# A change to a kernel

A Trainium2 kernel in raw Bass for eight cores. Each change is traced through the code before it is run; then its result is given, and at the end why.

## The inputs

From the reference program:

~~~python
D_MODEL = 1024
BATCH = 1
SEQ = 256
DEPTH = 1
PLE_DIM = 256
MOBA_HEADS = 8
MOBA_HEAD_DIM = 64
MOBA_BLOCK = 256
MOBA_TOPK = 3
MOBA_Q_CHUNK = 32
ROPE_THETA = 500000.0
PARTIAL_ROT = MOBA_HEAD_DIM // 4
MOBA_W = MOBA_HEADS * MOBA_HEAD_DIM
MLA_HEADS = 8
MLA_Q_LORA = 512
MLA_KV_LORA = 256
MLA_NOPE = 64
MLA_ROPE = 32
MLA_V = 64
MLA_QK = MLA_NOPE + MLA_ROPE
MLA_ROPE_THETA = 10000.0
ATTN_Q_BLOCK = 128
PEER_HEADS = 8
PEER_N_KEYS = 128
PEER_N_EXPERTS = PEER_N_KEYS * PEER_N_KEYS
PEER_KEY_DIM = 256
PEER_TOPK = 16
PEER_TOKEN_CHUNK = 128
N_BRANCH = 2
IN_SPLITS = [MOBA_W, 2 * MOBA_W, 3 * MOBA_W, 3 * MOBA_W + MLA_Q_LORA,
             3 * MOBA_W + MLA_Q_LORA + MLA_KV_LORA,
             3 * MOBA_W + MLA_Q_LORA + MLA_KV_LORA + MLA_ROPE,
             3 * MOBA_W + MLA_Q_LORA + MLA_KV_LORA + MLA_ROPE + D_MODEL]
IN_COLS = 3 * MOBA_W + MLA_Q_LORA + MLA_KV_LORA + MLA_ROPE + N_BRANCH * D_MODEL
DEEPNORM_ALPHA = (2.0 * DEPTH) ** 0.25
NEG_INF = -1e30
def setup_inputs(seed: int = 0) -> dict:
    key = jax.random.key(seed)
    ks = jax.random.split(key, 24)
    f32 = jnp.float32
    L, D = DEPTH, D_MODEL
    def nrm(k, shape, scale):
        return jax.random.normal(k, shape, f32) * scale
    return {
        "x": nrm(ks[0], (BATCH, SEQ, D), 1.0),
        "p": nrm(ks[1], (DEPTH, BATCH, SEQ, PLE_DIM), 1.0),
        "w_in": nrm(ks[2], (L, D, IN_COLS), D ** -0.5),
        "b_gates": nrm(ks[3], (L, N_BRANCH, D), 0.02),
        "mla_q_norm": 1.0 + nrm(ks[4], (L, MLA_Q_LORA), 0.02),
        "w_q_up": nrm(ks[5], (L, MLA_Q_LORA, MLA_HEADS * MLA_QK), MLA_Q_LORA ** -0.5),
        "mla_kv_norm": 1.0 + nrm(ks[6], (L, MLA_KV_LORA), 0.02),
        "w_kv_up": nrm(ks[7], (L, MLA_KV_LORA, MLA_HEADS * (MLA_NOPE + MLA_V)), MLA_KV_LORA ** -0.5),
        "w_branch_moba": nrm(ks[8], (L, MOBA_W, D), MOBA_W ** -0.5),
        "w_branch_mla": nrm(ks[9], (L, MLA_HEADS * MLA_V, D), (MLA_HEADS * MLA_V) ** -0.5),
        "w_out": nrm(ks[10], (L, D, D), D ** -0.5 * DEEPNORM_BETA),
        "ln1_g": 1.0 + nrm(ks[11], (L, D), 0.02),
        "ln1_b": nrm(ks[12], (L, D), 0.02),
        "peer_w_q": nrm(ks[13], (L, D, PEER_HEADS * PEER_KEY_DIM), D ** -0.5),
        "peer_sub_keys": nrm(ks[14], (L, PEER_HEADS, 2, PEER_N_KEYS, PEER_KEY_DIM // 2), (PEER_KEY_DIM // 2) ** -0.5),
        "peer_u": nrm(ks[15], (L, PEER_N_EXPERTS, D), D ** -0.5),
        "peer_v": nrm(ks[16], (L, PEER_N_EXPERTS, D), DEEPNORM_BETA),
        "w_ple_proj": nrm(ks[17], (L, PLE_DIM, D), PLE_DIM ** -0.5 * DEEPNORM_BETA),
        "w_ple_gate": nrm(ks[18], (L, D, D), D ** -0.5),
        "b_ple_gate": nrm(ks[19], (L, D), 0.02),
        "ln2_g": 1.0 + nrm(ks[20], (L, D), 0.02),
        "ln2_b": nrm(ks[21], (L, D), 0.02),
    }
def setup_inputs(seed=0):
    import zlib
    import numpy as np
    out = dict(_drawn_inputs(seed))
    spreads = {}
    factors = {'b_gates': 8.0,
     'mla_q_norm': 7.383,
     'mla_kv_norm': 5.68,
     'b_ple_gate': 30.446,
     'ln2_g': 8.792,
     'ln2_b': 8.126}
    for name, (base, spread) in spreads.items():
        noise = np.random.default_rng([zlib.crc32(name.encode()), seed]).standard_normal(out[name].shape)
        drawn = base * np.exp(spread * noise) if base else spread * noise
        out[name] = __import__('jax').numpy.asarray(drawn.astype(out[name].dtype))
    for name, factor in factors.items():
        out[name] = (out[name] * factor).astype(out[name].dtype)
    return out
~~~

## The kernel

This version passes the check below. Parts that the changes do not touch are left out, as marked.

~~~python
from contextlib import ExitStack
import numpy as np
import concourse.bass as bass
from concourse import mybir
CORES = 8
P = 128
D = 1024
T = 256
NT = T // P
KD = D // P
TC = T // CORES
Q = P // TC
DQ = D // Q
KQ = DQ // P
H = 8
DH = 64
ROT = DH // 4
QLORA, KVLORA, ROPE = 512, 256, 32
DQK = DH + ROPE
W = H * DH
Q0, K0, V0, CQ0, CKV0 = 0, W, 2 * W, 3 * W, 3 * W + QLORA
GATE0 = CKV0 + KVLORA + ROPE
CKR = KVLORA + ROPE
KL, KK, KW = QLORA // P, KVLORA // P, W // P
PH, NK, DKH, TK = 8, 128, 128, 16
HP = 2 * PH
HQ = HP // Q
PLE = 256
KP = PLE // P
EXPERTS = NK * NK
WARM, WARM_FROM = 3, 24
GATHERS = PH * TK // Q
SLOTS = 8
EXPERTS_FROM = (0, TK // 2, TK)
PLE_EARLY = 3
WE = 4
HALVES = 2
HC = DQ // HALVES
PROJ_BANKS = (2, 6)
ROUTE_BANKS = ((4, 5, 6), (0, 1, 3))
ALPHA = 2.0 ** 0.25
LN_EPS, RMS_EPS = 1e-5, 1e-6
NEG = -1e30
LOWEST = -3.0e38
F32 = mybir.dt.float32
U32 = mybir.dt.uint32
ALU = mybir.AluOpType
ACT = mybir.ActivationFunctionType
AX_X = mybir.AxisListType.X
C_ID, C_TOK, C_IOTA, C_POS, C_ROPE = 0, P, P + TC, P + TC + TK, P + TC + TK + 1
ROPE_W = 2 * ROT + 2 * ROPE
OWN = NT
C_QN = C_ROPE + (NT + 1) * ROPE_W
C_KVN = C_QN + KL
C_P = C_KVN + KK
C_COLS = C_P + KP * TC
R_GATE, R_LN1, R_PLE, R_LN2 = 0, 2, 4, 5
ROWS = 7
R_POS, R_SEL = ROWS * DQ, ROWS * DQ + T
ROW_CHUNKS = R_SEL // 512
KB = 1024
class Steps:
    def __init__(self, sem):
        self.sem = sem
        self.n = 0
    def done(self, ins):
        ins.then_inc(self.sem, 1)
        self.n += 1
    def wait(self, eng):
        eng.wait_ge(self.sem, self.n)
def memory(nc):
    m = {}
    base = -(-nc.sbuf_base // 32) * 32
    def put(name, shape, off, dt=F32):
        m[name] = nc.alloc_sbuf_tensor_at(name, shape, dt, offset=base + off)
        return off + -(-int(np.prod(shape[1:])) * 4 // 32) * 32
# ... lines 77 to 94 left out
    put("w_ple_gate", [P, KD, D], d)
    for s in range(SLOTS):
        half = SLOTS // 2
        put(f"uv{s}", [P, 2 * D], (b if s < half else a) + s % half * 2 * D * 4)
    o = put("consts", [P, C_COLS], d + 32 * KB)
# ... lines 100 to 168 left out
WIDE = ("w_k", "w_q", "w_v", "w_cq", "w_gate0", "w_gate1", "w_br", "w_out", "pwq0", "pwq1")
BLOCKS = ("w_ple_gate", "w_ple_proj")
GAP = 1024
PIECES = {"head": 2, "rows4": 1, "consts": 1, "w_k": 2, "w_q": 1, "w_v": 2, "w_cq": 1, "w_kv_up": 1, "w_q_up": 1,
          "w_gate0": 1, "w_gate1": 1, "w_br": 2, "w_out": 4, "subk": 1, "pwq0": 4, "pwq1": 4, "w_ple_gate": KD,
          "w_ple_proj": HALVES * KP}
SIGNALS = (
# ... lines 176 to 184 left out
def rope(nc, dve, dv, src, dst, tmp, table, heads, rot, done):
    half = rot // 2
    cos = table[:, 0:rot].unsqueeze(1).to_broadcast([P, heads, rot])
    sin = table[:, rot:2 * rot].unsqueeze(1).to_broadcast([P, heads, rot])
    a, b = (tmp[:, i, 0:heads * rot].rearrange("p (h d) -> p h d", d=rot) for i in range(2))
    dv.done(nc.vector.tensor_tensor(a, src, cos, ALU.mult))
    dv.done(nc.vector.tensor_tensor(b[:, :, 0:half], src[:, :, half:rot], sin[:, :, 0:half], ALU.mult))
    dv.done(nc.vector.tensor_tensor(b[:, :, half:rot], src[:, :, 0:half], sin[:, :, half:rot], ALU.mult))
    dv.wait(dve)
    done.done(nc.vector.tensor_tensor(dst, a, b, ALU.add))
    done.wait(dve)
def program(nc, io):
# ... lines 197 to 209 left out
    with ExitStack() as ctx:
        ps = [ctx.enter_context(nc.psum_tensor(f"bank{b}", [P, 512], F32)) for b in range(8)]
        s = {n: ctx.enter_context(nc.semaphore(n)) for n in SIGNALS}
        loaded = {n: [ctx.enter_context(nc.semaphore(f"{n}_piece{i}_in")) for i in range(count)] for n, count in PIECES.items()}
        uv_in = [ctx.enter_context(nc.semaphore(f"uv_slot{i}_in")) for i in range(SLOTS)]
        block = ctx.enter_context(nc.Block())
        def tile(bank, c, a, b):
            return ps[bank][c * TC:(c + 1) * TC, a:b]
        def cut(x, c):
            return x[:, c * TC:(c + 1) * TC]
        def arrived(eng, name, k=0):
            steps = m[name].shape[1] // PIECES[name]
            if k % steps == 0:
                eng.wait_ge(loaded[name][k // steps], 16)
        @block.sync
        def _(sp):
            def load(name, pieces=None):
                steps = m[name].shape[1] // PIECES[name]
                for i in range(PIECES[name]) if pieces is None else pieces:
                    k = slice(i * steps, (i + 1) * steps)
                    sp.dma_start(m[name][:, k], io[name][:, k]).then_inc(loaded[name][i], 16)
# ... lines 231 to 251 left out
        def _(pool):
            def gather(dst, table, index, arrived):
                pool.indirect_dma_start(out=dst, out_offset=None, in_=table, in_offset=bass.IndirectOffsetOnAxis(ap=index, axis=0)
                                        ).then_inc(arrived, 16)
            for g in range(GATHERS):
                if g in EXPERTS_FROM:
                    pool.wait_ge(s["experts_ready"], EXPERTS_FROM.index(g) + 1)
                if g >= SLOTS:
                    pool.wait_ge(s["values_done"], g - SLOTS + 1)
                else:
                    pool.wait_ge(s["pq_full"], g // (SLOTS // 2) + 1)
                gather(m[f"uv{g % SLOTS}"][:], io["uv"], m["expert"][:, g:g + 1], uv_in[g % SLOTS])
            for k in range(PLE_EARLY, KD):
                pool.dma_start(m["w_ple_gate"][:, k], io["w_ple_gate"][:, k]).then_inc(loaded["w_ple_gate"][k], 16)
# ... lines 266 to 268 left out
        def _(pe):
            def all_tokens(name, bank, full):
                cols = m[name].shape[2]
                for k in range(KD):
                    arrived(pe, name, k)
                    for n in range(NT):
                        last = nc.tensor.matmul(ps[bank + n][:, 0:cols], m["xT"][:, k, n * P:(n + 1) * P],
                                                m[name][:, k, :], start=(k == 0), stop=(k == KD - 1))
                last.then_inc(full, 1)
            def quartered(bank, at, cols, stationary, name, first=True, begin=0, steps=None, between=None):
                steps = m[name].shape[1] if steps is None else steps
                for k in range(steps):
                    arrived(pe, name, begin + k)
                    for c in range(Q):
                        last = nc.tensor.matmul(tile(bank, c, at, at + cols), stationary(k),
                                                m[name][:, begin + k, c * cols:(c + 1) * cols],
                                                start=(first and k == 0), stop=(k == steps - 1))
                    if between and k < steps - 1:
                        between(k)
                return last
            def turn(bank, at, x, width=P):
                return nc.tensor.transpose(ps[bank][0:width, at:at + P], x, ident)
# ... lines 291 to 410 left out
            def repeat(c):
                nc.tensor.matmul(ps[(2, 7)[c // 2]][:, c % 2 * DQ:(c % 2 + 1) * DQ], m["select"][:, c].rearrange("p j t -> p (j t)"),
                                 m["h"][:], start=True, stop=True).then_inc(s["hrep_full"], 1)
# ... lines 414 to 435 left out
            def keep_warm(cols):
                nc.tensor.matmul(ps[3][:, 256:256 + cols], ident, m["h_rep"][:, 0:cols], start=True, stop=True)
            for g in range(GATHERS):
                pe.wait_ge(s["diag_ready"], g + 1)
                for c in range(Q):
                    last = nc.tensor.matmul(tile(7, c, 0, DQ), m["w_diag"][:, g % WE, :],
                                            m[f"uv{g % SLOTS}"][:, D + c * DQ:D + (c + 1) * DQ],
                                            start=(g == 0), stop=(g == GATHERS - 1))
                last.then_inc(s["values_done"], 1)
# ... lines 445 to 473 left out
            def copy(dst, src):
                return nc.scalar.activation(dst, src, ACT.Copy)
            def spread(i, z, centred, var_part, var_full, std_ready):
                nc.scalar.activation(warm[:, 0:1], ident[:, 0:1], ACT.Sqrt)
                act.wait_ge(centred, 1)
                nc.scalar.activation(m["squared"][:], z, ACT.Square, accum_out=squares[:, i:i + 1]).then_inc(var_part, 1)
                act.wait_ge(var_full, 1)
                nc.scalar.activation(root[:, i:i + 1], ps[0][:, 2:3], ACT.Sqrt, bias=ln_eps).then_inc(std_ready, 1)
# ... lines 482 to 543 left out
            copy(m["mergedT"][:].rearrange("p i t -> p (i t)"), ps[6][:, 0:DQ]).then_inc(s["mergedT_ready"], 1)
            spread(0, m["z"][:], s["centred"], s["var_part"], s["var_full"], s["std_ready"])
            act.wait_ge(s["hT_full"], 1)
            copy(m["hT"][:].rearrange("p i t -> p (i t)"), ps[1][:, 0:DQ]).then_inc(s["hT_ready"], 1)
            for e, (pq, turned, _) in enumerate(ROUTE_BANKS):
                two = slice(2 * e, 2 * e + 2)
                act.wait_ge(s["pq_full"], e + 1)
                copy(m["pq"][:, two, :].rearrange("p i d -> p (i d)"), ps[pq][:, 0:2 * DKH]).then_inc(s["pq_ready"], 1)
                act.wait_ge(s["pqT_full"], e + 1)
                copy(m["pqT"][:, two, :].rearrange("p i d -> p (i d)"), ps[turned][:, 0:2 * P]).then_inc(s["pqT_ready"], 1)
                act.wait_ge(s["hrep_full"], 2 * e + 2)
                copy(m["h_rep"][:, e * 512:(e + 1) * 512], ps[(2, 7)[e]][:, :]).then_inc(s["hrep_ready"], 1)
            act.wait_ge(s["gate_in"], 1)
            for e in range(2):
                last = nc.scalar.activation(m["ex"][:, e, :], m["best"][:, e, :], ACT.Exp, bias=nbest[:, e:e + 1],
                                            accum_out=total[:, e:e + 1])
            last.then_inc(s["gate_exp"], 1)
            for g in range(GATHERS):
                act.wait_ge(s["dot_ready"], g + 1)
                nc.scalar.activation(m["act_gelu"][:, g:g + 1], m["act"][:, g:g + 1], ACT.Gelu).then_inc(s["gelu_ready"], 1)
            nc.scalar.activation(warm[:, 1:2], ident[:, 0:1], ACT.Sigmoid)
            act.wait_ge(s["rT_full"], 1)
            copy(m["rT"][:, 0, :], ps[1][:, 0:P]).then_inc(s["rT_even"], 1)
            act.wait_ge(s["logits_full"], 1)
            nc.scalar.activation(m["ple"][:], ps[4][:, 0:DQ], ACT.Sigmoid).then_inc(s["ple_sig"], 1)
            nc.scalar.activation(warm[:, 0:1], ident[:, 0:1], ACT.Sqrt)
            for i in range(HALVES):
                half = slice(i * HC, (i + 1) * HC)
                act.wait_ge(s["mean2_part"], i + 1)
                nc.scalar.activation(m["squared"][:, half], m["z2"][:, half], ACT.Square,
                                     accum_out=squares2[:, i:i + 1]).then_inc(s["var2_part"], 1)
            act.wait_ge(s["bias2_ready"], 1)
            act.wait_ge(s["var2_full"], 1)
            nc.scalar.activation(root[:, 1:2], ps[3][:, 0:1], ACT.Sqrt, bias=var_bias).then_inc(s["std2_ready"], 1)
        @block.vector
        def _(dve):
            dv = Steps(s["dve_step"])
            ckv_ready, k_roped, q_roped, qm_roped = (Steps(x) for x in (s["ckv_ready"], s["k_roped"], s["q_roped"], s["qm_roped"]))
            def table(which, rot):
                o = C_ROPE + which * ROPE_W + (0 if rot == ROT else 2 * ROT)
                return m["consts"][:, o:o + 2 * rot]
            def scale_and_shift(i, z, gain, std_ready, out, done):
                dv.done(nc.vector.tensor_tensor(out, z, rows[:, gain, :], ALU.mult))
                dve.wait_ge(std_ready, 1)
                dv.done(nc.vector.reciprocal(root[:, i:i + 1], root[:, i:i + 1]))
                dv.wait(dve)
                nc.vector.scalar_tensor_tensor(out=out, in0=out, scalar=root[:, i:i + 1], in1=rows[:, gain + 1, :],
                                               op0=ALU.mult, op1=ALU.add).then_inc(done, 1)
            nc.vector.memset(rms_eps, RMS_EPS)
            nc.vector.memset(ln_eps, LN_EPS)
            for name in ("qz", "qnz", "qrT"):
                nc.vector.memset(m[name][:], 0.0)
            nc.vector.memset(m["krT"][:], 0.0).then_inc(s["zeroed"], 1)
            arrived(dve, "consts")
            nc.vector.tensor_copy(m["select"][:], ident.rearrange("p (c t) -> p c t", c=Q).unsqueeze(2).to_broadcast([P, Q, Q, TC]))
            nc.vector.tensor_scalar(m["avg"][:].rearrange("p (j t) -> p j t", j=Q), tok.unsqueeze(1).to_broadcast([P, Q, TC]),
                                    1.0 / D, None, ALU.mult)
            dve.wait_ge(s["rows_ready"], ROW_CHUNKS)
            nc.vector.tensor_scalar(m["mask"][:], ps[3 + ROW_CHUNKS][:, R_POS % 512:R_POS % 512 + T],
                                    m["consts"][:, C_POS:C_POS + 1], NEG, ALU.is_gt, ALU.mult).then_inc(s["consts_made"], 1)
            dve.wait_ge(s["ckv_root"], 1)
            dv.done(nc.vector.reciprocal(rs, rs))
            dv.wait(dve)
            for n in range(NT):
                dv.done(nc.vector.tensor_scalar(m["ckv"][:, n, 0:KVLORA], ps[n][:, 0:KVLORA], rs[:, n:n + 1], None, ALU.mult))
                rope(nc, dve, dv, ps[n][:, KVLORA:CKR].unsqueeze(1), m["ckv"][:, n, KVLORA:CKR].unsqueeze(1), m["rope_tmp"],
                     table(n, ROPE), 1, ROPE, ckv_ready)
            for n in range(NT):
                dve.wait_ge(s["k_copied"], n + 1)
                x = m["k"][:, n, :].rearrange("p (h d) -> p h d", d=DH)[:, :, 0:ROT]
                rope(nc, dve, dv, x, x, m["rope_tmp"], table(n, ROT), H, ROT, k_roped)
            dve.wait_ge(s["ckvT_full"], 1)
            nc.vector.tensor_tensor(m["ckvT"][:], ps[0][:, :].rearrange("p (k t) -> p k t", t=T),
                                    m["consts"][:, C_KVN:C_KVN + KK].unsqueeze(2).to_broadcast([P, KK, T]),
                                    ALU.mult).then_inc(s["ckvT_ready"], 1)
            dve.wait_ge(s["q_copied"], 1)
            x = m["q"][:].rearrange("p (h d) -> p h d", d=DH)[:, :, 0:ROT]
            rope(nc, dve, dv, x, x, m["rope_tmp"], table(OWN, ROT), 2, ROT, q_roped)
            dve.wait_ge(s["cq_root"], 1)
            dv.done(nc.vector.reciprocal(cq_rs, cq_rs))
            dve.wait_ge(s["cqT_full"], 1)
            nc.vector.tensor_tensor(m["cqT"][:].rearrange("p (c t) -> p c t", c=Q),
                                    ps[7][:, P:2 * P].rearrange("p (c t) -> p c t", c=Q),
                                    m["consts"][:, C_QN:C_QN + KL].unsqueeze(2).to_broadcast([P, KL, TC]),
                                    ALU.mult).then_inc(s["cqT_ready"], 1)
            dv.wait(dve)
            dve.wait_ge(s["qup_full"], 1)
            qm_roped.done(nc.vector.tensor_scalar(m["qm"][:], ps[7][:, 2 * P:2 * P + 2 * DQK], cq_rs, None, ALU.mult))
            qm_roped.wait(dve)
            x = m["qm"][:, P:2 * DQK].rearrange("p (e d) -> p e d", e=2)
            rope(nc, dve, dv, x, x, m["rope_tmp"], table(OWN, ROPE), 2, ROPE, qm_roped)
            for i in range(4):
                b, e = divmod(i, 2)
                dve.wait_ge(s["scores_full"], b + 1)
                dv.done(nc.vector.tensor_tensor_reduce(
                    out=m["probs"][:, i, :], in0=ps[4 + b][:, e * T:(e + 1) * T], in1=m["mask"][:],
                    scale=(DH ** -0.5, DQK ** -0.5)[b], scalar=LOWEST, op0=ALU.add, op1=ALU.max, accum_out=mx[:, i:i + 1]))
                dv.wait(dve)
                nc.vector.tensor_scalar(nmx[:, i:i + 1], mx[:, i:i + 1], -1.0, None, ALU.mult).then_inc(s["nmax_ready"], 1)
            dve.wait_ge(s["gate_full"], 1)
            nc.vector.tensor_tensor(m["sig"][:, 0, :], ps[2][:, 0:DQ], rows[:, R_GATE, :], ALU.add).then_inc(s["gate_biased"], 1)
            dve.wait_ge(s["probs_ready"], 4)
            dv.done(nc.vector.reciprocal(rden, den))
            dv.wait(dve)
            for b in range(2):
                dve.wait_ge(s["y_full"], b + 1)
                for e in range(2):
                    i = 2 * b + e
                    nc.vector.tensor_scalar(m["y"][:, b, e * DH:(e + 1) * DH], ps[b][:, e * DH:(e + 1) * DH],
                                            rden[:, i:i + 1], None, ALU.mult).then_inc(s["y_ready"], 1)
            dve.wait_ge(s["gate_full"], 2)
            nc.vector.tensor_tensor(m["sig"][:, 1, :], ps[3][:, 0:DQ], rows[:, R_GATE + 1, :], ALU.add).then_inc(s["gate_biased"], 1)
            for b in range(2):
                dve.wait_ge(s["sig_ready"], b + 1)
                dve.wait_ge(s["branch_full"], b + 1)
                dv.done(nc.vector.tensor_tensor(m["sig"][:, b, :], ps[4 + b][:, 0:DQ], m["sig"][:, b, :], ALU.mult))
            dv.wait(dve)
            nc.vector.tensor_tensor(m["z"][:], m["sig"][:, 0, :], m["sig"][:, 1, :], ALU.add).then_inc(s["merged_ready"], 1)
            dve.wait_ge(s["mix_full"], 1)
            nc.vector.scalar_tensor_tensor(out=m["z"][:], in0=m["x_own"][:], scalar=ALPHA, in1=ps[7][:, 0:DQ], op0=ALU.mult,
                                           op1=ALU.add, accum_out=sums[:, 0:1]).then_inc(s["mean_part"], 1)
            dve.wait_ge(s["mean_full"], 1)
            nc.vector.tensor_scalar(m["z"][:], m["z"][:], ps[0][:, 0:1], None, ALU.subtract).then_inc(s["centred"], 1)
            dve.wait_ge(s["centred"], 1)
            scale_and_shift(0, m["z"][:], R_LN1, s["std_ready"], m["h"][:], s["h_ready"])
            def top16(pairs):
                for src, _, vals, _ in pairs:
                    dv.done(nc.vector.max(vals[:, 0:8], src))
                dv.wait(dve)
                for src, rest, vals, idx in pairs:
                    dv.done(nc.vector.match_replace(rest, vals[:, 0:8], src, LOWEST))
                    dv.done(nc.vector.max_index(idx[:, 0:8], vals[:, 0:8], src))
                dv.wait(dve)
                for _, rest, vals, _ in pairs:
                    dv.done(nc.vector.max(vals[:, 8:16], rest))
                dv.wait(dve)
                for _, rest, vals, idx in pairs:
                    dv.done(nc.vector.max_index(idx[:, 8:16], vals[:, 8:16], rest))
                dv.wait(dve)
            def name_experts(e, lo, hi):
                n, these = hi - lo, slice(lo, hi)
                dv.done(nc.vector.tensor_scalar(m["bab"][:, e, 0, these], m["bpos"][:, e, these], 4, None, ALU.logical_shift_right))
                dv.done(nc.vector.tensor_scalar(m["bab"][:, e, 1, these], m["bpos"][:, e, these], TK - 1, None, ALU.bitwise_and))
                dv.wait(dve)
                dv.done(nc.vector.tensor_copy(m["babf"][:, e, :, these], m["bab"][:, e, :, these]))
                dv.wait(dve)
                grid = [P, 2, n, TK]
                eq = m["eq"][:, e, 0:2 * n, :].rearrange("p (s k) a -> p s k a", s=2)
                dv.done(nc.vector.tensor_tensor(eq, m["babf"][:, e, :, these].unsqueeze(3).to_broadcast(grid),
                                                iota16.unsqueeze(1).unsqueeze(1).to_broadcast(grid), ALU.is_equal))
                dv.wait(dve)
                dv.done(nc.vector.tensor_tensor(eq, eq, m["topf"][:, 2 * e:2 * e + 2, :].unsqueeze(2).to_broadcast(grid), ALU.mult))
                dv.wait(dve)
                dv.done(nc.vector.tensor_reduce(m["key"][:, e, :, these], eq, AX_X, ALU.add))
                dv.wait(dve)
                nc.vector.scalar_tensor_tensor(out=m["expert"][:, e * TK + lo:e * TK + hi], in0=m["key"][:, e, 0, these],
                                               scalar=float(NK), in1=m["key"][:, e, 1, these], op0=ALU.mult,
                                               op1=ALU.add).then_inc(s["experts_ready"], 1)
            for e in range(2):
                dve.wait_ge(s["sims_full"], e + 1)
                two = slice(2 * e, 2 * e + 2)
                top16([(ps[ROUTE_BANKS[e][2]][:, i * NK:(i + 1) * NK], m["sims2"][:, 2 * e + i, :], m["topv"][:, 2 * e + i, :],
                        m["topi"][:, 2 * e + i, :]) for i in range(2)])
                dv.done(nc.vector.tensor_copy(m["topf"][:, two, :], m["topi"][:, two, :]))
                grid = [P, TK, TK]
                dv.done(nc.vector.tensor_tensor(m["cand"][:, e, :].rearrange("p (a b) -> p a b", a=TK),
                                                m["topv"][:, 2 * e, :].unsqueeze(2).to_broadcast(grid),
                                                m["topv"][:, 2 * e + 1, :].unsqueeze(1).to_broadcast(grid), ALU.add))
                dv.wait(dve)
                cand, cand2, best, bpos = m["cand"][:, e, :], m["cand2"][:, e, :], m["best"][:, e, :], m["bpos"][:, e, :]
                if e == 0:
                    for lo in (0, TK // 2):
                        these = slice(lo, lo + TK // 2)
                        dv.done(nc.vector.max(best[:, these], cand2 if lo else cand))
                        dv.wait(dve)
                        dv.done(nc.vector.max_index(bpos[:, these], best[:, these], cand2 if lo else cand))
                        dv.wait(dve)
                        name_experts(e, lo, lo + TK // 2)
                        if lo == 0:
                            dv.done(nc.vector.match_replace(cand2, best[:, these], cand, LOWEST))
                            dv.wait(dve)
                else:
                    top16([(cand, cand2, best, bpos)])
                    name_experts(e, 0, TK)
            nc.vector.tensor_scalar(nbest, m["best"][:, :, 0], -1.0, None, ALU.mult).then_inc(s["gate_in"], 1)
            dve.wait_ge(s["gate_exp"], 1)
            dv.done(nc.vector.reciprocal(inverse, total))
            dv.wait(dve)
            for e in range(2):
                dv.done(nc.vector.tensor_scalar(m["gates"][:, e * TK:(e + 1) * TK], m["ex"][:, e, :], inverse[:, e:e + 1],
                                                None, ALU.mult))
            dv.wait(dve)
            def diagonal(g):
                dve.wait_ge(s["gelu_ready"], g + 1)
                if g >= WE:
                    dve.wait_ge(s["values_done"], g - WE + 1)
                nc.vector.tensor_scalar(m["w_diag"][:, g % WE, :], tok, m["act_gelu"][:, g:g + 1], m["gates"][:, g:g + 1],
                                        ALU.mult, ALU.mult).then_inc(s["diag_ready"], 1)
            dve.wait_ge(s["hrep_ready"], 2)
            for g in range(GATHERS):
                dve.wait_ge(uv_in[g % SLOTS], 16 * (g // SLOTS + 1))
                u = m[f"uv{g % SLOTS}"][:, 0:D]
                nc.vector.scalar_tensor_tensor(out=u, in0=u, scalar=1.0, in1=m["h_rep"][:], op0=ALU.mult, op1=ALU.mult,
                                               accum_out=m["act"][:, g:g + 1]).then_inc(s["dot_ready"], 1)
                if g:
                    diagonal(g - 1)
            diagonal(GATHERS - 1)
            dve.wait_ge(s["values_done"], GATHERS)
            nc.vector.scalar_tensor_tensor(out=m["r"][:], in0=m["h"][:], scalar=ALPHA, in1=ps[7][:, 0:DQ],
                                           op0=ALU.mult, op1=ALU.add).then_inc(s["r_ready"], 1)
            dve.wait_ge(s["rT_full"], 2)
            nc.vector.tensor_copy(m["rT"][:, 1, :], ps[5][:, 0:P]).then_inc(s["rT_odd"], 1)
            dve.wait_ge(s["ple_sig"], 1)
            dve.wait_ge(s["r_ready"], 1)
            for i in range(HALVES):
                half = slice(i * HC, (i + 1) * HC)
                dve.wait_ge(s["proj_full"], i + 1)
                dv.done(nc.vector.tensor_tensor(m["z2"][:, half], m["ple"][:, half], ps[PROJ_BANKS[i]][:, 0:HC], ALU.mult))
                dv.wait(dve)
                nc.vector.scalar_tensor_tensor(out=m["z2"][:, half], in0=m["z2"][:, half], scalar=1.0, in1=m["r"][:, half],
                                               op0=ALU.mult, op1=ALU.add, accum_out=sums2[:, i:i + 1]).then_inc(s["mean2_part"], 1)
            dve.wait_ge(s["mean2_full"], 1)
            dv.done(nc.vector.tensor_scalar(mean_neg, ps[0][:, 0:1], -1.0, None, ALU.mult))
            dv.wait(dve)
            nc.vector.scalar_tensor_tensor(out=var_bias, in0=ps[0][:, 0:1], scalar=mean_neg, in1=ln_eps, op0=ALU.mult,
                                           op1=ALU.add).then_inc(s["bias2_ready"], 1)
            dve.wait_ge(s["mean2_part"], HALVES)
            dv.done(nc.vector.scalar_tensor_tensor(out=m["y_out"][:], in0=m["z2"][:], scalar=ps[0][:, 0:1], in1=rows[:, R_LN2, :],
                                                   op0=ALU.subtract, op1=ALU.mult))
            dve.wait_ge(s["std2_ready"], 1)
            dv.done(nc.vector.reciprocal(root[:, 1:2], root[:, 1:2]))
            dv.wait(dve)
            nc.vector.scalar_tensor_tensor(out=m["y_out"][:], in0=m["y_out"][:], scalar=root[:, 1:2], in1=rows[:, R_LN2 + 1, :],
                                           op0=ALU.mult, op1=ALU.add).then_inc(s["out_ready"], 1)
def token_order(core):
    return np.roll(np.arange(T), -core * TC)
def constants(core):
    c = np.zeros((P, C_P), np.float32)
    c[:, C_ID:C_ID + P] = np.eye(P, dtype=np.float32)
    order = token_order(core)
    own = np.tile(order[:TC], Q)
    c[:, C_POS] = own
    c[:, C_TOK:C_TOK + TC] = np.tile(np.eye(TC, dtype=np.float32), (Q, 1))
    c[:, C_IOTA:C_IOTA + TK] = np.arange(TK)
    for n, pos in enumerate([order[:P], order[P:], own]):
        o = C_ROPE + n * ROPE_W
        for rot, theta in ((ROT, 500000.0), (ROPE, 10000.0)):
            inv = np.power(np.float32(theta), -np.arange(0, rot, 2, dtype=np.float32) / np.float32(rot))
            ang = pos.astype(np.float32)[:, None] * inv[None, :].astype(np.float32)
            cos, sin = np.cos(ang), np.sin(ang)
            c[:, o:o + 2 * rot] = np.concatenate([cos, cos, -sin, sin], axis=1)
            o += 2 * rot
    return c
def kernel(**inputs):
    import concourse.bacc as bacc
    from concourse.bass_utils import run_bass_kernel_spmd
    i = {k: np.asarray(v) for k, v in inputs.items()}
    def tall(w):
        return w.reshape(-1, P, w.shape[1]).transpose(1, 0, 2)
    x, w_in = i["x"][0], i["w_in"][0]
    q_up = i["w_q_up"][0].reshape(QLORA, Q, 2, DQK)
    q_up = np.concatenate([q_up[..., :DH].reshape(QLORA, Q, 2 * DH), q_up[..., DH:].reshape(QLORA, Q, 2 * ROPE)], axis=2)
    kv_up = i["w_kv_up"][0].reshape(KVLORA, H, 2, DH).transpose(0, 2, 1, 3)
    pwq = tall(i["peer_w_q"][0]).reshape(P, KD, Q, 2, 2 * DKH)
    ple_proj = tall(i["w_ple_proj"][0]).reshape(P, KP, Q, HALVES, HC).transpose(0, 3, 1, 2, 4)
    row = [i["b_gates"][0][0], i["b_gates"][0][1]] + [i[n][0] for n in ("ln1_g", "ln1_b", "b_ple_gate", "ln2_g", "ln2_b")]
    shared = {
        "w_k": tall(w_in[:, K0:K0 + W]),
        "w_q": tall(w_in[:, Q0:Q0 + W]),
        "w_cq": tall(w_in[:, CQ0:CQ0 + QLORA]),
        "w_v": tall(w_in[:, V0:V0 + W]),
        "w_gate0": tall(w_in[:, GATE0:GATE0 + D]),
        "w_gate1": tall(w_in[:, GATE0 + D:GATE0 + 2 * D]),
        "w_q_up": tall(q_up.reshape(QLORA, H * DQK)),
        "w_kv_up": tall(kv_up.reshape(KVLORA, 2 * W)),
        "w_br": np.concatenate([tall(i["w_branch_moba"][0]), tall(i["w_branch_mla"][0])], axis=1),
        "w_out": tall(i["w_out"][0]),
        "pwq0": pwq[:, :, :, 0].reshape(P, KD, D),
        "pwq1": pwq[:, :, :, 1].reshape(P, KD, D),
        "subk": i["peer_sub_keys"][0].reshape(HP, NK, DKH).transpose(2, 0, 1),
        "w_ple_proj": ple_proj.reshape(P, HALVES * KP, Q * HC),
        "w_ple_gate": tall(i["w_ple_gate"][0]),
        "uv": np.concatenate([i["peer_u"][0], i["peer_v"][0]], axis=1),
    }
    rows = np.stack(row).reshape(ROWS, Q, DQ).transpose(1, 0, 2).reshape(Q, ROWS * DQ)
    groups = np.repeat(np.eye(Q, dtype=np.float32), TC, axis=1)
    norms = [i["mla_q_norm"][0].reshape(KL, P).T, i["mla_kv_norm"][0].reshape(KK, P).T]
    wide = {n: shared[n].shape for n in WIDE}
    for n in WIDE:
        shared[n] = np.pad(shared[n].reshape(P, -1), ((0, 0), (0, GAP)))
    for n in BLOCKS:
        shared[n] = shared[n].transpose(1, 0, 2)
    shared = {n: np.ascontiguousarray(a) for n, a in shared.items()}
    feeds = []
    for core in range(CORES):
        t = slice(core * TC, (core + 1) * TC)
        const = constants(core)
        const[:, C_QN:C_P] = np.concatenate(norms, axis=1)
        own = {"head": np.concatenate([tall(x[token_order(core)].T), tall(w_in[:, CKV0:CKV0 + CKR])], axis=2),
               "consts": np.concatenate([const, tall(i["p"][0, 0][t].T).reshape(P, KP * TC)], axis=1),
               "rows4": np.concatenate([rows, np.tile(token_order(core).astype(np.float32), (Q, 1)), groups], axis=1)}
        feeds.append({f"{n}_dram": np.ascontiguousarray(a) for n, a in {**shared, **own}.items()})
    nc = bacc.Bacc("TRN2", target_bir_lowering=False, num_devices=1)
    io = {}
    for name, a in feeds[0].items():
        short, shape = name[:-len("_dram")], a.shape
        if short in wide:
            shape = wide[short]
        ap = nc.dram_tensor(name, a.shape, mybir.dt.from_np(a.dtype), kind="ExternalInput").ap()
        if short in wide:
            ap = ap[:, 0:shape[1] * shape[2]].rearrange("p (k d) -> p k d", k=shape[1])
        if short in BLOCKS:
            ap = ap.rearrange("k p d -> p k d")
        io[short] = ap
    io["out"] = nc.dram_tensor("out_dram", (P, DQ), F32, kind="ExternalOutput").ap()
    program(nc, io)
    r = run_bass_kernel_spmd(nc, feeds, core_ids=list(range(CORES)))
    out = np.stack([r.results[c]["out_dram"] for c in range(CORES)])
    return np.ascontiguousarray(out.reshape(CORES, Q, TC, DQ).transpose(0, 2, 1, 3)).reshape(1, T, D)
~~~

## The check

Each version is built for the chip and then run in the instruction-level simulator with its race detector on. The run must end, and the outputs must be finite and agree with the reference within bounds. A version can fail by a data race, a semaphore race, a deadlock, NaN or inf, wrong values, a read of memory that it has not written, or a refusal by the build. The simulator fills memory that was never written with NaN and refuses most reads of bytes that still belong to an earlier tile.

## Change 1, to the kernel above

~~~diff
--- before.py
+++ after.py
@@ -741,11 +741,13 @@
                                         ALU.mult, ALU.mult).then_inc(s["diag_ready"], 1)
             dve.wait_ge(s["hrep_ready"], 2)
             for g in range(GATHERS):
+                if g >= SLOTS:
+                    diagonal(g - 1)
                 dve.wait_ge(uv_in[g % SLOTS], 16 * (g // SLOTS + 1))
                 u = m[f"uv{g % SLOTS}"][:, 0:D]
                 nc.vector.scalar_tensor_tensor(out=u, in0=u, scalar=1.0, in1=m["h_rep"][:], op0=ALU.mult, op1=ALU.mult,
                                                accum_out=m["act"][:, g:g + 1]).then_inc(s["dot_ready"], 1)
-                if g:
+                if 0 < g < SLOTS - 1:
                     diagonal(g - 1)
             diagonal(GATHERS - 1)
             dve.wait_ge(s["values_done"], GATHERS)
~~~

### Trace

1. The diff has two edits in the vector engine's expert loop.
   - Added: `if g >= SLOTS: diagonal(g - 1)`, placed before the `uv_in` wait and before the dot product of trip g.
   - Altered: the trailing `if g:` becomes `if 0 < g < SLOTS - 1:`.
   - Touched: `m["w_diag"]` (WE = 4 slots), `act_gelu`, `gates`, and the semaphores `gelu_ready`, `values_done`, `diag_ready`, `uv_in`, `dot_ready`. Tile shapes and operands stay as they were.

2. Constants: PH * TK = 128 and Q = P // TC = 128 // 32 = 4, so GATHERS = 32. SLOTS = 8.

3. Old order of calls: trip 0 calls nothing, trips 1 to 31 call diagonal(0) to diagonal(30), and the line after the loop calls diagonal(31). That is 32 calls, hence 32 increments of `diag_ready`.

4. New order, run by hand.
   - g = 0: dot 0, no diagonal.
   - g = 1: dot 1, then diagonal(0), since 0 < 1 < 7.
   - g = 6: dot 6, then diagonal(5).
   - g = 7: `g >= SLOTS` is false, and `0 < 7 < 7` is false, so dot 7 only.
   - g = 8: diagonal(7), then dot 8.
   - g = 20: diagonal(19), then dot 20.
   - g = 31: diagonal(30), then dot 31. After the loop comes diagonal(31).

5. Which index is missing? The trailing branch gives 0 to 5, the leading branch gives 7 to 30, and the tail gives 31. Index 6 is called nowhere. Calls total 6 + 24 + 1 = 31.

6. Does moving diagonal(g - 1) in front of dot g stall by itself? Take g = 8: diagonal(7) waits `gelu_ready` >= 8, which the scalar engine gives after `dot_ready` 8; dots 0 to 7 are already issued. It waits `values_done` >= 7 - 4 + 1 = 4, and PE trip 3 needs `diag_ready` >= 4, given by diagonal(0) to (3). The wait is met.

7. Then dot 8 waits `uv_in[0]` >= 32, whose gather 8 needs `values_done` >= 1. That is met too. In general diagonal(g - 1) needs `values_done` >= g - 4, so PE trip g - 5 needs `diag_ready` >= g - 4, and g - 2 increments exist by then. The gathers need even less. The loop runs through to diagonal(31).

8. What does PE do at trip 6? `pe.wait_ge(s["diag_ready"], g + 1)` asks for 7. Increments 1 to 6 come from diagonal(0) to (5), and the seventh comes from diagonal(7), which writes w_diag slot 3. PE reads slot 6 % 4 = 2, still holding diagonal(2)'s matrix. The product is finite but has stale weights, so gather 6's contribution is wrong.

9. Is that also a race? Slot 2 is next written by diagonal(10), which waits `values_done` >= 7, after PE trip 6. For PE trip 7, slot 3 was written by diagonal(7), and its next writer diagonal(11) waits `values_done` >= 8. From trip 6 on, each wait is met one diagonal later than before, so the writer of the slot PE reads is always earlier than the increment awaited. The slot reuse waits keep their meaning. No unordered access appears.

10. The uv slots: gather g + 8 waits `values_done` >= g + 1. PE trip g finishes only after a diagonal of index at least g, and that diagonal waited for `gelu_ready` >= g + 1, hence for dot g's completion. The in-place write to the u half is over before the gather overwrites it, and the v half's arrival was awaited by the vector engine before that diagonal.

11. `diag_ready` is incremented only in `diagonal` on the vector queue among the printed lines, so no other engine's increment competes. Its final value is 31.

12. PE trip 31 waits `diag_ready` >= 32. The vector engine has issued diagonal(31), the 31st increment, and sits in `dve.wait_ge(s["values_done"], GATHERS)`, asking for 32. `values_done` stands at 31, because PE's 32nd increment follows the blocked wait. Neither side can move. Lines 445 to 473 of the PE and later code are left out, but any PE instruction there that comes after this wait queues behind it.

13. Weighing: the stale weights at PE trip 6 come earlier in time, but a value comparison needs the run to end, and no output is stored since `out_ready` is never raised. Stale weights are finite, so no NaN is expected from them. The missing diagonal(6) leaves the count one short on every schedule, so the forecast is a hang at PE trip 31.

Verdict before the run: it deadlocks (chance of passing: 2 in 100).

### Result

The version deadlocked.

~~~text
DeadlockException: Deadlock detected!
simulate(): machine quiescent with 35 timeline(s) still parked — deadlock:
  core 0 I-1031: parked on SemWait { wait: SyncWait { sync_type: semaphore, id: 189, ant_name: Some("diag_ready"), wait_mode: sem_ge_imm, wait_value: Some(32), wait_reg: None }, receive_overhead_ns: 29 }
  core 0 I-1281: parked on SemWait { wait: SyncWait { sync_type: semaphore, id: 135, ant_name: Some("rT_full"), wait_mode: sem_ge_imm, wait_value: Some(1), wait_reg: None }, receive_overhead_ns: 8 }
[cut]
~~~

## Trying a fix

Steps 5 and 12 found this: I-1031's wait for `diag_ready` at 32 is the wait of PE trip 31, and 31 increments exist. I-1281's wait for `rT_full` at 1 is downstream. The repair must restore diagonal(6), in order, at trip 7; only the trailing bound is wrong.

~~~diff
--- before.py
+++ after.py
@@ -748,5 +748,5 @@
                 nc.vector.scalar_tensor_tensor(out=u, in0=u, scalar=1.0, in1=m["h_rep"][:], op0=ALU.mult, op1=ALU.mult,
                                                accum_out=m["act"][:, g:g + 1]).then_inc(s["dot_ready"], 1)
-                if 0 < g < SLOTS - 1:
+                if 0 < g < SLOTS:
                     diagonal(g - 1)
             diagonal(GATHERS - 1)
~~~

Trips 1 to 7 now build diagonals 0 to 6, trips 8 to 31 build 7 to 30, and the tail builds 31: 32 increments in index order. Diagonal(g - 1) before dot g needs only dot g - 1 and `values_done` of g - 4, both reachable. Slot reuse in `w_diag` and `uv` keeps its waits. The remaining risk is a second fault hidden behind the hang in code that is left out; the original kernel passed through the same code, so it is small. Chance of passing: 96 in 100.

The patched version passed the check.

The run confirms that the program ends with values in bounds; the patched version was not run on a chip. The patch cures the fault and gives up nothing: trip 7 keeps the dot-first order of trips 1 to 6, and trips 8 to 31 keep the new one. No other place needs mending. "I-1281's wait for `rT_full` at 1 is downstream" is only likely, since the lines that raise `rT_full` are left out.

## Why change 1 failed

The increments of a semaphore must reach the highest count that a `wait_ge` asks for; the rule comes from the code, and the message confirms it. Before the change a single `if g:`, with the call after the loop, issued every index once. A chip would hang as well, since the Trainium skill's "Debugging Trainium Hangs" lists unsatisfiable semaphore waits as a cause of kernel hangs (not run).

The trace in hindsight. The forecast was right. Step 5 decided it, and step 12 carried the count to PE's last wait; both hold. The message does not show the stale weights of step 8, which follow from the code alone; the patched version does not have them. Step 12 touched PE lines left out, but its cycle rests on printed waits.

To carry over. When calls in an unrolled loop are split between two guarded places, list the index issued on every trip, the boundary trips included, and compare the total of increments with the consumer's last wait.
